# Two-layer transformer trunk with forget-gate attention, convolution, MLP and gated embeddings

A Trainium2 kernel in Tile, and a series of changes to it. Each change is traced through the code, then its result is given.

The kernel runs 512 tokens of width 1024 through two layers, each a mixer, a squared-ReLU MLP and a gated per-layer embedding; the mixer is forget-gate attention in layer 0 and a short convolution in layer 1. The fp32 operands of most matmuls are split into a high and a low F32R part, and `mm3` accumulates three products of them into one PSUM bank; in seven of its eight groups the MLP's down projection uses seven block products in place of eight. Weights stream by DMA into 14 `raws` slots, are split by Activation and by DVE or GpSimd into `pages` (70 slots), and matmul outputs rotate through 8 PSUM banks. The semaphores that tracked dependencies need are generated, while `tc.manual_schedule` keeps the written order of the named engines in a few regions. `put_off`, `need` and `prepare` decide where in the code transposes and weight splits are written among the matmuls.

## The inputs

The reference program's inputs, by name, type and shape:

~~~text
x: float32 [1, 512, 1024]
p: float32 [2, 1, 512, 256]
norm_g: float32 [2, 6, 1024]
w_attn_in: float32 [1, 1024, 3088]
b_forget: float32 [1, 16]
w_attn_out: float32 [1, 1024, 1024]
w_conv_in: float32 [1, 1024, 3072]
conv_w: float32 [1, 3, 1024]
w_conv_out: float32 [1, 1024, 1024]
w_mlp_up: float32 [2, 1024, 4096]
w_mlp_down: float32 [2, 4096, 1024]
w_ple_proj: float32 [2, 256, 1024]
w_ple_gate: float32 [2, 1024, 1024]
~~~

## The kernel

This version passes the check below.

~~~python
from contextlib import ExitStack
import concourse.bass as bass
import concourse.tile as tile
from concourse import mybir
from concourse._compat import with_exitstack
from concourse.masks import make_identity
F32 = mybir.dt.float32
F32R = mybir.dt.float32r
AF = mybir.ActivationFunctionType
ALU = mybir.AluOpType
PSUM = bass.MemoryType.PSUM
DRAM = bass.MemoryType.DRAM
P = 128
D = 1024
S = 512
H = 16
HD = 64
FF = 4096
KT = D // P
NB = S // P
EPS = 1e-6
NEG = -1e30
PUT_OFF = 46000
LAG = 2
AHEAD = 2
STACK = 6
PAGES = 70
RAWS = 14
LEAD = 1
V_CHUNKS = ((768, 272), (0, 512), (512, 256))
SOON = 8
O_SOON = 1
FEW = 4
BLOCKS = ((0, 0), (1, 0), (0, 1), (1, 1), (2, 1), (3, 1), (2, 0), (3, 0))
EARLY = 4
BY_HAND = 2
SCORED = 12
LEFT = 10
LATE = 0
WARM = 8
PLE_OFF = 34000
PRODUCTS = {
    1: ("A11", "B11"), 2: ("A12", "B21"), 3: ("S4", "B22"), 4: ("A22", "T4"),
    5: ("S1", "T1"), 6: ("S2", "T2"), 7: ("S3", "T3"),
}
STEPS = (1, 2, 4, 5, 6, 7, 3)
class Pair:
    def __init__(self, hi, lo):
        self.hi, self.lo = hi, lo
    def at(self, view):
        return Pair(view(self.hi), view(self.lo))
@with_exitstack
def trunk(ctx: ExitStack, tc, g4T, x, xT, pT, g, g0T, wv, wqk, bf, wo, wci, cw, wco, wup, wdn, wpp, wpg, out):
    nc = tc.nc
    pool = lambda name, bufs, **k: ctx.enter_context(tc.tile_pool(name=name, bufs=bufs, **k))
    consts = pool("consts", 1)
    raws = pool("raws", RAWS)
    normed = pool("normed", 1)
    pages = pool("pages", PAGES)
    small = pool("small", 8)
    psum = pool("psum", 8, space=PSUM)
    dram = pool("dram", 1, space=DRAM)
    def page(name, dtype=F32):
        return pages.tile([P, S], dtype, tag="pg", name=name)
    def bank(name):
        return psum.tile([P, S], F32, tag="ps", name=name)
    def stat(name, n=1, dtype=F32):
        return small.tile([P, n], dtype, tag=f"st{n}", name=name, bufs=32 if n == 1 else 8)
    ident = consts.tile([P, P], F32, tag="ident", name="ident")
    make_identity(nc, ident)
    junk = consts.tile([P, S], F32, tag="junk", name="junk")
    neg_half = consts.tile([P, 1], F32, tag="neg_half", name="neg_half")
    nc.gpsimd.memset(neg_half, -0.5)
    g4_cols = []
    loads, order, where, ready, fetched, begun = [], [], {}, {}, [], [0]
    derived = {}
    def plan(key, src):
        where[key] = len(order)
        order.append((key, len(loads)))
        loads.append(src)
    def plan_down(l, gr):
        at = {}
        for name, r, c in (("B11", 0, 0), ("B21", 1, 0), ("B12", 0, 1), ("B22", 1, 1)):
            for p in range(2):
                at[name, p] = len(loads)
                loads.append(wdn[l, c, 4 * gr + 2 * p + r])
        for i in STEPS:
            name = PRODUCTS[i][1]
            for p in range(2):
                where["dn", l, gr, name, p] = len(order)
                order.append((("dn", l, gr, name, p), at if name[0] == "T" else at[name, p]))
        derived[l, gr] = at
    def fetch(upto):
        while len(fetched) < min(upto, len(loads)):
            n = len(fetched)
            raw = raws.tile([P, S], F32, tag="raw", name=f"raw{n}")
            fetched.append(raw)
            src = loads[n]
            nc.sync.dma_start(raw[:, : src.shape[-1]], src)
    def derive(l, gr):
        at = derived.pop((l, gr))
        fetch(max(at.values()) + 1)
        B = {key: fetched[n][:, :S] for key, n in at.items()}
        for p in range(2):
            for name, a, b in (("T1", "B12", "B11"), ("T3", "B22", "B12"), ("T2", "B22", "T1"),
                               ("T4", "B21", "T2")):
                t = page(f"{name}_{l}_{gr}_{p}")
                derived[l, gr, name, p] = t
                B[name, p] = t[:, :S]
                nc.gpsimd.tensor_tensor(out=B[name, p], in0=B[a, p], in1=B[b, p], op=ALU.subtract)
    def prepare(upto):
        while begun[0] < min(upto, len(order)):
            n = begun[0]
            begun[0] += 1
            key, at = order[n]
            if key[0] == "dn" and key[1:3] in derived:
                derive(*key[1:3])
            hi, lo = page(f"wh{n}", F32R), page(f"wl{n}", F32R)
            if isinstance(at, dict):
                raw, eng, w = derived.pop(key[1:]), nc.gpsimd, S
            else:
                fetch(at + 1)
                raw, eng, w = fetched[at], nc.vector, loads[at].shape[-1]
                fetched[at] = None
            if key[0] == "pg":
                c = g4_cols[key[1]][:, key[3] : key[3] + 1]
                nc.scalar.mul(hi[:, :w], raw[:, :w], c)
                nc.vector.scalar_tensor_tensor(
                    out=lo[:, :w], in0=raw[:, :w], scalar=c, in1=hi[:, :w].bitcast(F32),
                    op0=ALU.mult, op1=ALU.subtract,
                )
            else:
                split(hi[:, :w], lo[:, :w], raw[:, :w], eng)
            ready[key] = Pair(hi[:, :w], lo[:, :w])
    def wide(*key, soon=SOON):
        prepare(where[key] + 1 + soon)
        return ready[key]
    def narrow(*key, k, c, soon=SOON):
        c += k % 2 * 256
        return wide(*key, k // 2, soon=soon).at(lambda u: u[:, c : c + P])
    for l in range(2):
        if l == 0:
            for c, (_, width) in enumerate(V_CHUNKS):
                for k in range(KT * width // 512 if width < 272 else KT):
                    plan(("v", c, k), wv[c][k])
            for i in range(KT):
                for j in range(4):
                    plan(("qk", i, j), wqk[i, j])
            for k in range(KT):
                for n in range(2):
                    plan(("o", n, k), wo[n, k])
        else:
            for i in range(0, KT, 2):
                for s, key in enumerate((("cu", i), ("b", i), ("cu", i + 1))):
                    for j in range(4):
                        plan((*key, j), wci[3 * (i // 2) + s, j])
            for n in range(2):
                for k in range(KT):
                    plan(("co", n, k), wco[n, k])
        for gr in range(8):
            for i in range(2):
                for j in range(4):
                    plan(("up", l, 2 * gr + i, j), wup[l, 2 * gr + i, j])
            if gr < 7:
                plan_down(l, gr)
                continue
            for n in range(2):
                for f in range(4):
                    plan(("dn", l, gr, n, f), wdn[l, n, 4 * gr + f])
        for k in range(2):
            plan(("p", l, k), pT[l, :, k, :])
        for n in range(2):
            for k in range(2):
                plan(("pp", l, n, k), wpp[l, n, k])
        for n in range(2):
            for k in range(KT):
                plan(("pg", l, n, k), wpg[l, n, k])
    streamed, later = [0], []
    def put_off(key, work, columns=PUT_OFF):
        later.append((streamed[0] + columns, key, work))
    def due():
        while later and later[0][0] <= streamed[0]:
            later.pop(0)[2]()
    def need(*keys):
        while any(k in keys for _, k, _ in later):
            later.pop(0)[2]()
    def mm3(ps, a, b, start, stop):
        nc.tensor.matmul(ps, a.hi, b.hi, start=start, stop=False)
        nc.tensor.matmul(ps, a.hi, b.lo, start=False, stop=False)
        nc.tensor.matmul(ps, a.lo, b.hi, start=False, stop=stop)
        streamed[0] += 3 * ps.shape[-1]
        due()
    def split(hi, lo, src, eng=nc.vector):
        nc.scalar.copy(hi, src)
        eng.tensor_tensor(out=lo, in0=src, in1=hi.bitcast(F32), op=ALU.subtract)
    def split_by(hi, lo, src, by):
        nc.scalar.mul(hi, src, by)
        nc.vector.scalar_tensor_tensor(
            out=lo, in0=src, scalar=by, in1=hi.bitcast(F32), op0=ALU.mult, op1=ALU.subtract
        )
    def gain(l, i):
        ts = [page(f"g{l}_{i}_{n}") for n in range(2)]
        for n in range(2):
            nc.sync.dma_start(
                ts[n][:, :S],
                g[6 * l + i : 6 * l + i + 1, n * S : (n + 1) * S].partition_broadcast(P),
            )
        return ts
    def rstd(parts, name):
        v = stat(f"{name}_v")
        nc.gpsimd.tensor_scalar(
            out=v, in0=parts[0], scalar1=parts[1], scalar2=EPS, op0=ALU.add, op1=ALU.add
        )
        return inverse_root(v, name)
    def inverse_root(v, name):
        y = stat(f"{name}_y")
        nc.gpsimd.tensor_tensor(out=y, in0=v, in1=neg_half, op=ALU.pow)
        return y
    def squares(src, name, to=junk):
        ss = stat(name)
        nc.scalar.activation(to, src, AF.Square, scale=D**-0.5, accum_out=ss)
        return ss
    def stats(t, xs, name):
        return rstd([squares(xs[n][:, :S], f"{name}_q{n}_{t}") for n in range(2)], f"{name}_r{t}")
    def scaled(t, n, xs, r, gB, name):
        h = page(f"{name}_h{t}_{n}")
        nc.vector.scalar_tensor_tensor(
            out=h[:, :S], in0=xs[n][:, :S], scalar=r, in1=gB[n][:, :S],
            op0=ALU.mult, op1=ALU.mult,
        )
        return h
    def turned(t, n, h, name):
        ps = bank(f"{name}_p{t}_{n}")
        for j in range(4):
            nc.tensor.transpose(ps[:, j * P : (j + 1) * P], h[:, j * P : (j + 1) * P], ident)
        return ps
    def keep(t, n, ps, hT):
        to = lambda h: h[:, 4 * n : 4 * n + 4, t * P : (t + 1) * P]
        split(to(hT.hi), to(hT.lo), ps.rearrange("p (j c) -> p j c", j=4))
    def pre_norm(t, xs, gB, hT, name):
        r = stats(t, xs, name)
        hs = [scaled(t, n, xs, r, gB, name) for n in range(2)]
        def turn():
            for n in range(2):
                keep(t, n, turned(t, n, hs[n], name), hT)
        put_off(t, turn)
    def turn_block(t, xs, hT, name, columns):
        def turn():
            for n in range(2):
                keep(t, n, turned(t, n, xs[n], name), hT)
        put_off(t, turn, columns)
    turned_x = Pair(
        *(normed.tile([P, KT, S], F32R, tag=f"hT{s}", name=f"hT{s}") for s in "hl")
    )
    def gained(m, gB, n, name, out=None):
        mg = page(name) if out is None else out
        nc.vector.tensor_tensor(out=mg[:, :S], in0=m, in1=gB[n][:, :S], op=ALU.mult)
        return mg
    def residual(t, mg, sums, xs, name):
        r = rstd(sums, f"{name}_r{t}")
        for n in range(2):
            nc.vector.scalar_tensor_tensor(
                out=xs[n][:, :S], in0=mg[n][:, :S], scalar=r, in1=xs[n][:, :S],
                op0=ALU.mult, op1=ALU.add,
            )
    def load_x(name, t):
        xs = [page(f"{name}{t}_{n}") for n in range(2)]
        for n in range(2):
            nc.sync.dma_start(xs[n][:, :S], x[t * P : (t + 1) * P, n * S : (n + 1) * S])
        return xs
    def tokens_of(pair, t):
        return pair.at(lambda h: h[:, t * P : (t + 1) * P])
    def tokens(pair, k, t):
        return pair.at(lambda h: h[:, k, t * P : (t + 1) * P])
    def soon(t, n):
        return FEW if n else SOON
    def mixer_out(kind, lhs, xs, gB, then, opened):
        mgs, sums = {}, {}
        for t, n in BLOCKS:
            if (t, n) == (2, 0):
                prepare(where[kind, 1, KT - 1] + 1 + SOON)
            at = (t, n) in opened
            ps = opened.pop((t, n)) if at else bank(f"{kind}{n}_{t}")
            for k in range(KT - 1 if at else 0, KT):
                mm3(ps, lhs(k, t), wide(kind, n, k, soon=soon(t, n)), k == 0, k == KT - 1)
            sums[t, n] = squares(ps, f"{kind}s{n}_{t}")
            mgs[t, n] = gained(ps, gB, n, f"{kind}m{n}_{t}")
            if (t, 1 - n) in mgs:
                residual(t, *([d.pop((t, i)) for i in range(2)] for d in (mgs, sums)), xs[t],
                         f"{kind}r")
                then(t)
    def attention(hT, first_xT, g0_col, first_x, by_hand):
        b_f = consts.tile([P, H], F32, tag="bf", name="b_f")
        vs = [[page(f"v{t}_{i}", F32R) for i in range(4)] for t in range(NB)]
        n_f = NB * H
        logit = stat("logit", n_f)
        lf = Pair(stat("lf_h", n_f, F32R), stat("lf_l", n_f, F32R))
        neg_c = dram.tile([NB, H, S], F32, tag="neg_c", name="neg_c")
        def logs():
            e, u, lg = stat("f_e", n_f), stat("f_u", n_f), stat("f_l", n_f)
            neg = stat("f_n", n_f)
            nc.vector.tensor_scalar(out=neg, in0=logit, scalar1=-1.0, scalar2=None, op0=ALU.mult)
            nc.vector.tensor_tensor(out=neg, in0=logit, in1=neg, op=ALU.min)
            nc.scalar.activation(e, neg, AF.Exp)
            nc.vector.tensor_scalar(out=u, in0=e, scalar1=1.0, scalar2=None, op0=ALU.add)
            nc.scalar.activation(lg, u, AF.Ln)
            rest, ru = stat("f_r", n_f), stat("f_ru", n_f)
            nc.vector.scalar_tensor_tensor(
                out=rest, in0=u, scalar=-1.0, in1=e, op0=ALU.add, op1=ALU.subtract
            )
            nc.vector.reciprocal(ru, u)
            nc.vector.tensor_tensor(out=rest, in0=rest, in1=ru, op=ALU.mult)
            nc.vector.tensor_tensor(out=lg, in0=lg, in1=rest, op=ALU.subtract)
            logf = stat("logf", n_f)
            nc.vector.scalar_tensor_tensor(
                out=logf, in0=logit, scalar=0.0, in1=lg, op0=ALU.min, op1=ALU.subtract
            )
            split(lf.hi, lf.lo, logf)
        def sums_of_logs(tri):
            ps_c = bank("ps_c")
            for b in range(NB):
                for half in (lf.hi, lf.lo):
                    nc.tensor.matmul(
                        ps_c[:H, b * P :], half[:, b * H : (b + 1) * H], tri[:, : S - b * P],
                        start=b == 0 and half is lf.hi, stop=b == NB - 1 and half is lf.lo,
                    )
            c_T = page("c_T")
            nc.vector.tensor_copy(c_T[:H, :S], ps_c[:H, :])
            for b in range(NB):
                n = (b + 1) * P
                t = page(f"neg_c{b}")
                nc.vector.tensor_scalar(
                    out=t[:H, :n], in0=c_T[:H, :n], scalar1=c_T[:H, b * P : b * P + 1],
                    scalar2=-1.0, op0=ALU.subtract, op1=ALU.mult,
                )
                nc.sync.dma_start(neg_c[b, :, :n], t[:H, :n])
        def keep_v(c, t, ps):
            c0, width = V_CHUNKS[c]
            n_v = min(width, D - c0)
            if n_v < width:
                nc.vector.scalar_tensor_tensor(
                    out=logit[:, t * H : (t + 1) * H], in0=ps[:, n_v:width], scalar=r0[t],
                    in1=b_f, op0=ALU.mult, op1=ALU.add,
                )
            for c1 in range(0, n_v, 256):
                src = ps[:, c1 : c1 + 256].rearrange("p (h d) -> p h d", d=HD)
                block = vs[t][(c0 + c1) // 256].rearrange("p (h r) -> p h r", r=P)
                split_by(block[:, :, :HD], block[:, :, HD:], src, r0[t])
        def values(c, t):
            ps = bank(f"v{c}_{t}")
            for k in range(KT):
                w = wide("v", c, k // 2).at(lambda u: u[:, k % 2 * 256 : k % 2 * 256 + 256])
                mm3(ps[:, :256], tokens(hT, k, t), w, k == 0, k == KT - 1)
            keep_v(c, t, ps)
        stacked, probs, outs, both = {}, {}, {}, {}
        def project(i):
            own = slice(0, HD), slice(HD, P)
            q = [page(f"q{e}_{i}", F32R) for e in range(2)]
            keys = [Pair(page(f"kh{e}_{i}", F32R), page(f"kl{e}_{i}", F32R)) for e in range(2)]
            for e in range(2):
                nc.gpsimd.memset(keys[e].lo[own[1 - e], :S].bitcast(F32), 0.0)
            for s in (1, 0):
                ps = bank(f"qk{i}_{s}")
                for k in range(KT):
                    mm3(
                        ps, narrow("qk", i, k=k, c=s * P),
                        hT.at(lambda h: h[:, k, :]), k == 0, k == KT - 1,
                    )
                    if k < KT - 1:
                        yield
                scaled_ps = page(f"qk{i}_{s}")[:, :S]
                nc.vector.tensor_tensor(out=scaled_ps, in0=ps, in1=r_row[:, :S], op=ALU.mult)
                ps = scaled_ps
                if s == 0:
                    for e in range(2):
                        hi, lo = q[e][own[e], :S], q[e][own[1 - e], :S]
                        nc.scalar.mul(hi, ps[own[e], :], HD**-0.5)
                        nc.vector.scalar_tensor_tensor(
                            out=lo, in0=ps[own[e], :], scalar=HD**-0.5, in1=hi.bitcast(F32),
                            op0=ALU.mult, op1=ALU.subtract,
                        )
                else:
                    for e in range(2):
                        split(keys[e].hi[own[e], :S], keys[e].lo[own[e], :S], ps[own[e], :])
                    for e in range(2):
                        nc.scalar.copy(keys[e].hi[own[1 - e], :S], ps[own[e], :])
                yield
            stacked[i] = q, keys
        def bias(h):
            i, e = h // 2, h % 2
            if e == 0:
                both[i] = page(f"pr{i}")
            long, rest = page(f"prl{h}"), page(f"prr{h}")
            probs[h] = [
                rest[:, 384:512], both[i][:, 256 * e : 256 * e + 256], rest[:, :384], long[:, :S],
            ]
            for b, pr in enumerate(probs[h]):
                n = (b + 1) * P
                nc.sync.dma_start(pr, neg_c[b, h : h + 1, :n].partition_broadcast(P))
                nc.gpsimd.affine_select(
                    out=pr[:, b * P : n], in_=pr[:, b * P : n], compare_op=ALU.is_ge,
                    fill=NEG, base=0, pattern=[[-1, P]], channel_multiplier=1,
                )
        def scores(i, b):
            n = (b + 1) * P
            nm = max(n, 256)
            heads = [(2 * i + e, bank(f"sc{2 * i + e}_{b}")) for e in range(2)]
            for (h, ps), at, key in zip(heads, *stacked[i]):
                for s, to in enumerate((key.hi, key.lo)):
                    nc.tensor.matmul(
                        ps[:, :nm], at[:, b * P : n], to[:, :nm], start=s == 0, stop=s == 1
                    )
            for h, ps in heads:
                pr = probs[h][b]
                nmx, sm, rs = (stat(f"{s}{h}_{b}") for s in ("nmx", "sm", "rs"))
                nc.vector.tensor_tensor_reduce(
                    out=pr, in0=ps[:, :n], in1=pr, scale=-1.0, scalar=3e38, op0=ALU.add,
                    op1=ALU.min, accum_out=nmx,
                )
                nc.scalar.activation(pr, pr, AF.Exp, bias=nmx, scale=-1.0, accum_out=sm)
                nc.vector.reciprocal(rs, sm)
                nc.gpsimd.tensor_scalar(out=pr, in0=pr, scalar1=rs, scalar2=None, op0=ALU.mult)
        weights, mixed = {}, {}
        def turn(h, j):
            ps = bank(f"pT{h}_{j}")
            for b in range(j, NB):
                nc.tensor.transpose(
                    ps[:, b * P : (b + 1) * P], probs[h][b][:, j * P : (j + 1) * P], ident
                )
            lo_q = min(j * P, S - 256)
            ph, pl = page(f"ph{h}_{j}", F32R), page(f"pl{h}_{j}", F32R)
            if lo_q < j * P:
                for z in (ph, pl):
                    nc.gpsimd.memset(z[:, lo_q : j * P].bitcast(F32), 0.0)
            split(ph[:, j * P : S], pl[:, j * P : S], ps[:, j * P :])
            weights[h, j] = (ph, pl)
        def mix(h, j):
            e = h % 2
            if j == 0:
                mixed[h] = bank(f"ps_o{h}")
                if e == 0:
                    outs[h // 2] = page(f"oT{h // 2}")
            ps_o = mixed[h]
            lo_q = min(j * P, S - 256)
            v = vs[j][h // 4][:, h % 4 * P : (h % 4 + 1) * P]
            ph, pl = weights.pop((h, j))
            nc.tensor.matmul(ps_o[:, lo_q:], v, ph[:, lo_q:S], start=j == 0, stop=False)
            nc.tensor.matmul(ps_o[:, lo_q:], v, pl[:, lo_q:S], start=False, stop=j == NB - 1)
            if j == NB - 1:
                a, b = slice(64 * e, 64 * e + 64), slice(64 - 64 * e, 128 - 64 * e)
                o2 = page(f"o2{h}")
                nc.scalar.copy(o2[a, :S], ps_o[b, :])
                nc.vector.tensor_tensor(
                    out=outs[h // 2][a, :S], in0=ps_o[a, :], in1=o2[a, :S], op=ALU.add
                )
                if e == 1:
                    complete.append(h // 2)
                    split_o()
        banks_o = {}
        oT, complete, streaming = [], [], [True]
        def split_o():
            if streaming:
                return
            if not oT:
                oT.append(turned_x)
            while complete:
                k = complete.pop(0)
                split(oT[0].hi[:, k, :], oT[0].lo[:, k, :], outs.pop(k)[:, :S])
        def out_part(ts, ks):
            streaming.clear()
            split_o()
            for k in ks:
                for t in ts:
                    for n in range(2):
                        if (t, n) not in banks_o:
                            banks_o[t, n] = bank(f"o{n}_{t}")
                        w = wide("o", n, k, soon=O_SOON)
                        mm3(banks_o[t, n], tokens(oT[0], k, t), w, k == 0, False)
                        yield
        def stream():
            for i in range(1, KT):
                yield from project(i)
            yield from out_part((0,), range(6))
            yield from out_part((1,), range(6))
            prepare(where["o", 1, KT - 1] + 1)
            yield from out_part((0, 1), (6,))
        nc.sync.dma_start(b_f, bf[0:1, :].partition_broadcast(P))
        E = mybir.EngineType
        r0 = {}
        r_row, every = page("r_row"), page("every")
        nc.gpsimd.memset(every[:, :P], 1.0)
        def begin(banks, w, width):
            a = [tokens(hT, 0, t) for t in range(NB)]
            for ts in (0, 1), (2, 3):
                for s, b in enumerate((w.hi, w.lo)):
                    for t in ts:
                        nc.tensor.matmul(banks[t][:, :width], a[t].hi, b, start=s == 0, stop=False)
            for t in range(NB):
                nc.tensor.matmul(banks[t][:, :width], a[t].lo, w.hi, start=False, stop=False)
            streamed[0] += 3 * NB * width
        def chunk(c, after):
            width = V_CHUNKS[c][1]
            banks = [bank(f"v{c}_{t}") for t in range(NB)]
            for k in range(KT):
                w = wide("v", c, k, soon=0)
                if c == 0:
                    for h in (slice(0, 256), slice(256, S)) if k == 0 else (slice(0, S),):
                        split_by(
                            hT.hi[:, k, h], hT.lo[:, k, h], first_xT[k][:, h], g0_col[:, k : k + 1]
                        )
                if c == 0 and k == 0:
                    begin(banks, w, width)
                else:
                    for t in range(NB):
                        mm3(banks[t][:, :width], tokens(hT, k, t), w, k == 0, k == KT - 1)
                after(k)
            return banks
        with tc.manual_schedule(engines={E.PE, E.DVE, E.Activation}):
            banks = {0: chunk(0, lambda k: None)}
            def between(k):
                t = k - 1
                if 0 <= t < NB:
                    r0[t] = stats(t, first_x[t], "n0")
                    nc.gpsimd.tensor_scalar(
                        out=every[:, (t + 1) * P : (t + 2) * P] if t < NB - 1 else diag[:, :P],
                        in0=ident, scalar1=r0[t], scalar2=None, op0=ALU.mult,
                    )
                if k >= NB:
                    keep_v(0, k - NB, banks[0][k - NB])
                    prepare(where["v", 2, 0] + 1 + k - NB)
            diag = page("diag")
            banks[1] = chunk(1, between)
            prepare(where["qk", 0, 0] + 2)
            spread = bank("r_row")
            for t in range(NB):
                nc.tensor.matmul(
                    spread[:, t * P : (t + 1) * P], every[:, :P],
                    every[:, (t + 1) * P : (t + 2) * P] if t < NB - 1 else diag[:, :P],
                    start=True, stop=True,
                )
            for t in range(NB):
                keep_v(1, t, banks[1][t])
            nc.scalar.copy(r_row[:, :S], spread)
        tri = page("tri", F32R)
        ones = page("ones")
        nc.gpsimd.memset(ones[:, :S], 1.0)
        nc.gpsimd.affine_select(
            out=ones[:, :S], in_=ones[:, :S], compare_op=ALU.is_ge, fill=0.0, base=0,
            pattern=[[1, S]], channel_multiplier=-1,
        )
        nc.vector.tensor_copy(tri[:, :S], ones[:, :S])
        logs()
        for t in range(NB):
            values(2, t)
            if t == 1:
                sums_of_logs(tri)
        bias(0)
        bias(1)
        for _ in project(0):
            pass
        main = stream()
        for _ in range(8):
            next(main)
        n_sc, done = 4 * H, 8
        for c in range(-SCORED, n_sc + LAG):
            if c == n_sc - BY_HAND:
                by_hand.enter_context(tc.manual_schedule(engines={E.PE}))
            last = n_sc - SCORED - 8
            share = (
                2 * (c + SCORED + 1) if c < last
                else 112 + (c - last + 1) * (28 - LEFT) // (SCORED + 7 + LAG)
            )
            while done < max(share + AHEAD, min(share + STACK, 112)):
                next(main, None)
                done += 1
            if 0 <= c < n_sc:
                turn(c // 4, c % 4)
            if c >= LAG:
                mix((c - LAG) // 4, (c - LAG) % 4)
            if c % 2 == 0 and c + SCORED < n_sc:
                scores((c + SCORED) // 8, (c + SCORED) % 8 // 2)
            for h in range(2, H):
                if c == 8 * (h // 2) - SCORED - (7 if h % 2 == 0 else 4):
                    bias(h)
        for _ in main:
            pass
        return oT[0], banks_o
    def conv(hT):
        taps = consts.tile([P, KT, 3], F32, tag="taps", name="taps")
        nc.sync.dma_start(taps, cw)
        ys = []
        def project(key, s, name, lo, hi):
            need(*range(lo // P, hi // P))
            ps = bank(name)
            for k in range(KT):
                mm3(
                    ps[:, : hi - lo], narrow(*key, k=k, c=s * P),
                    hT.at(lambda h: h[:, k, lo:hi]), k == 0, k == KT - 1,
                )
            return ps
        def gates(i, z, lo, hi):
            n = hi - lo
            c = project(("cu", i), 0, f"c{i}_{lo}", lo, hi)
            u = project(("cu", i), 1, f"u{i}_{lo}", lo, hi)
            cs = page(f"cs{i}_{lo}")
            nc.scalar.copy(cs[:, :n], c[:, :n])
            nc.vector.tensor_tensor(
                out=z[:, lo:hi], in0=u[:, :n], in1=cs[:, :n], op=ALU.mult
            )
        def finish(i, z, y, lo, hi):
            n = hi - lo
            b = project(("b", i - i % 2), i % 2, f"b{i}_{lo}", lo, hi)
            a = page(f"za{i}_{lo}")
            nc.scalar.mul(a[:, :n], z[:, lo:hi], taps[:, i, 2:3])
            for w in (1, 0):
                c = max(2 - w - lo, 0)
                nc.vector.scalar_tensor_tensor(
                    out=a[:, c:n], in0=z[:, lo + c + w - 2 : hi + w - 2],
                    scalar=taps[:, i, w : w + 1], in1=a[:, c:n], op0=ALU.mult, op1=ALU.add,
                )
            nc.vector.tensor_tensor(out=a[:, :n], in0=b[:, :n], in1=a[:, :n], op=ALU.mult)
            split(y.hi[:, lo:hi], y.lo[:, lo:hi], a[:, :n])
        for i0 in range(0, KT, 2):
            zs, both = [], []
            for i in (i0, i0 + 1):
                zs.append(page(f"z{i}"))
                both.append(Pair(page(f"yh{i}", F32R), page(f"yl{i}", F32R)))
            for lo, hi in ((0, 256), (256, 512)) if i0 == 0 else ((0, 512),):
                gates(i0, zs[0], lo, hi)
                finish(i0, zs[0], both[0], lo, hi)
                gates(i0 + 1, zs[1], lo, hi)
                need(*range(NB))
                finish(i0 + 1, zs[1], both[1], lo, hi)
            ys += both
        return lambda k, t: tokens_of(ys[k], t)
    def mlp(l, hT, xs, then, late):
        acc = {}
        def square(out, r):
            nc.scalar.activation(out, r, AF.Square)
        def up(gr, done, soon=lambda f: SOON):
            for lo, hi in ((0, 256), (256, 512)) if gr == 0 else ((0, 512),):
                n = hi - lo
                for f in range(4):
                    need(*range(lo // P, hi // P), *(range(NB) if f == 3 else ()))
                    ps = bank(f"up{l}_{gr}_{f}_{lo}")
                    for k in range(KT):
                        mm3(
                            ps[:, :n], narrow("up", l, 2 * gr + f // 2, k=k, c=f % 2 * P, soon=soon(f)),
                            hT.at(lambda h: h[:, k, lo:hi]), k == 0, k == KT - 1,
                        )
                    r = page(f"r{l}_{gr}_{f}_{lo}")
                    nc.scalar.activation(r[:, :n], ps[:, :n], AF.Relu)
                    done(f, lo, hi, r)
        def halves(gr, f, names, src, A):
            w = S // 2 * len(names)
            part = Pair(*(page(f"{names[0]}{s}{l}_{gr}_{f}", F32R) for s in "hl"))
            split(part.hi[:, :w], part.lo[:, :w], src[:, :w])
            for name, c in zip(names, (slice(0, S // 2), slice(S // 2, S))):
                A[name, f // 2] = part.at(lambda h: h[:, c])
        def quarters(gr, f, q, s, A):
            L, R = slice(0, S // 2), slice(S // 2, S)
            sums = lambda out, a, b, op: nc.gpsimd.tensor_tensor(out=out, in0=a, in1=b, op=op)
            if f % 2 == 0:
                s[f] = page(f"s34{l}_{gr}_{f}")
                sums(s[f][:, L], q[f][:, L], q[f][:, R], ALU.subtract)
                return
            left, right = q[f - 1], q[f]
            halves(gr, f, ("A12", "A22"), right, A)
            s12, s34 = page(f"s12{l}_{gr}_{f}"), s[f - 1]
            sums(s12[:, L], left[:, R], right[:, R], ALU.add)
            sums(s12[:, R], s12[:, L], left[:, L], ALU.subtract)
            sums(s34[:, R], right[:, L], s12[:, R], ALU.subtract)
            halves(gr, f, ("S1", "S2"), s12, A)
            halves(gr, f, ("S3", "S4"), s34, A)
        def down(gr, A):
            for i in STEPS:
                a_name, b_name = PRODUCTS[i]
                banks = [bank(f"dn{l}_{gr}_{i}{s}") for s in range(2)]
                for p in range(2):
                    w = wide("dn", l, gr, b_name, p)
                    for s in range(2):
                        mm3(
                            banks[s], A[a_name, p].at(lambda h: h[:, s * P : (s + 1) * P]), w,
                            p == 0, p == 1,
                        )
                for s in range(2):
                    if gr == 0:
                        acc[i, s] = page(f"acc{l}_{i}_{s}")
                        nc.scalar.copy(acc[i, s][:, :S], banks[s])
                    else:
                        a = acc[i, s][:, :S]
                        nc.vector.tensor_tensor(out=a, in0=banks[s], in1=a, op=ALU.add)
        def combine():
            for s in range(2):
                for to, i in ((2, 1), (6, 1), (7, 6), (4, 7), (6, 5), (3, 6), (5, 7)):
                    a = acc[to, s][:, :S]
                    nc.gpsimd.tensor_tensor(out=a, in0=a, in1=acc[i, s][:, :S], op=ALU.add)
            return {
                (2 * half + s, n): acc[i, s]
                for s in range(2) for i, half, n in ((2, 0, 0), (3, 0, 1), (4, 1, 0), (5, 1, 1))
            }
        for gr in range(7):
            A, s, q = {}, {}, {f: page(f"q{l}_{gr}_{f}") for f in range(4)}
            def done(f, lo, hi, r):
                square(q[f][:, lo:hi], r[:, : hi - lo])
                if lo == 0 and f % 2 == 0:
                    halves(gr, f, ("A11",), q[f], A)
                if hi == S:
                    quarters(gr, f, q, s, A)
            up(gr, done)
            down(gr, A)
        total, hs, gB = combine(), [], []
        def done(f, lo, hi, r):
            h = Pair(*(page(f"h{s}{l}_{f}", F32R) for s in "hl"))
            nc.scalar.activation(h.hi[:, :S], r[:, :S], AF.Square)
            sq = page(f"q{l}_{f}")
            square(sq[:, :S], r[:, :S])
            nc.vector.tensor_tensor(
                out=h.lo[:, :S], in0=sq[:, :S], in1=h.hi[:, :S].bitcast(F32), op=ALU.subtract
            )
            hs.append(h)
            if f == LATE:
                gB.extend(late())
        up(7, done, lambda f: SOON + 2 * f)
        for t in range(NB):
            banks = [bank(f"dn{l}_7_{t}_{n}") for n in range(2)]
            for f, n in [(f, n) for f in range(4) for n in range(2)] if t == 0 else [
                (f, n) for n in range(2) for f in range(4)
            ]:
                w = wide("dn", l, 7, n, f, soon=14)
                mm3(banks[n], tokens_of(hs[f], t), w, f == 0, f == 3)
            for n in range(2):
                a = total[t, n][:, :S]
                nc.vector.tensor_tensor(out=a, in0=banks[n], in1=a, op=ALU.add)
            fs = [total[t, n][:, :S] for n in range(2)]
            sums = [squares(f, f"fs{l}_{t}_{n}") for n, f in enumerate(fs)]
            mg = [gained(f, gB, n, None, total[t, n]) for n, f in enumerate(fs)]
            residual(t, mg, sums, xs[t], f"mr{l}")
            then(t)
    def ple(l, hT, xs, rs, gB, then):
        def proj(t, n):
            pe = bank(f"pp{l}_{n}_{t}")
            for k in range(2):
                mm3(
                    pe, tokens_of(wide("p", l, k), t),
                    wide("pp", l, n, k), k == 0, k == 1,
                )
            return pe
        def last(t, n, other, before):
            pe = proj(t, n)
            gate, e, mg, sq = (page(f"{s}_last") for s in ("gate", "e", "em", "es"))
            cut = [slice(c, c + S // 2) for c in (0, S // 2)]
            v0, v = stat("last_e"), stat("last_v")
            for c in cut:
                ps = bank(f"pg{l}_{n}_{t}_{c.start}")[:, : S // 2]
                for k in range(KT):
                    w = wide("pg", l, n, k, soon=0).at(lambda u: u[:, c])
                    mm3(ps, tokens(hT, k, t), w, k == 0, k == KT - 1)
                nc.scalar.activation(gate[:, c], ps, AF.Sigmoid, scale=rs[t])
                nc.vector.tensor_tensor(out=e[:, c], in0=pe[:, c], in1=gate[:, c], op=ALU.mult)
                if c.start == 0:
                    q = squares(e[:, c], "last_q", junk[:, c])
                    nc.gpsimd.tensor_scalar(
                        out=v0, in0=before, scalar1=q, scalar2=EPS, op0=ALU.add, op1=ALU.add
                    )
                else:
                    nc.vector.tensor_tensor_reduce(
                        out=sq[:, c], in0=e[:, c], in1=e[:, c], scale=1.0 / D, scalar=v0,
                        op0=ALU.mult, op1=ALU.add, accum_out=v,
                    )
                nc.vector.tensor_tensor(out=mg[:, c], in0=e[:, c], in1=gB[n][:, c], op=ALU.mult)
            r = inverse_root(v, "last")
            for m, at, q in ((other, 1 - n, nc.sync), (mg, n, nc.scalar)):
                to = xs[t][at][:, :S]
                nc.vector.scalar_tensor_tensor(
                    out=to, in0=m[:, :S], scalar=r, in1=to, op0=ALU.mult, op1=ALU.add
                )
                then(t, at, q)
        early = [proj(t, n) for t, n in BLOCKS[:EARLY]]
        mgs, sums = {}, {}
        for t, n in BLOCKS:
            need(t)
            if (t, n) == (2, 0):
                prepare(where["pg", l, 1, KT - 1] + 1 + SOON)
            pe = early.pop(0) if early else None
            if l == 1 and (t, n) == BLOCKS[-1]:
                last(t, n, mgs[t, 1 - n], sums[t, 1 - n])
                break
            ps = bank(f"pg{l}_{n}_{t}")
            for k in range(KT):
                w = wide("pg", l, n, k, soon=soon(t, n))
                mm3(ps, tokens(hT, k, t), w, k == 0, k == KT - 1)
            gate = page(f"gate{l}_{n}_{t}")
            nc.scalar.activation(gate[:, :S], ps, AF.Sigmoid, scale=rs[t])
            pe = pe or proj(t, n)
            e = page(f"e{l}_{n}_{t}")
            nc.vector.tensor_tensor(out=e[:, :S], in0=pe, in1=gate[:, :S], op=ALU.mult)
            sums[t, n] = squares(e[:, :S], f"es{l}_{n}_{t}")
            mgs[t, n] = gained(e[:, :S], gB, n, f"em{l}_{n}_{t}")
            if (t, 1 - n) in mgs:
                residual(t, *([d.pop((t, i)) for i in range(2)] for d in (mgs, sums)), xs[t],
                         f"er{l}")
                then(t)
    g0_col = consts.tile([P, KT], F32, tag="g0_col", name="g0_col")
    warm = page("warm")
    nc.vector.memset(warm[:, :S], 0.0)
    first_xT = [page(f"xT{k}") for k in range(KT)]
    with tc.manual_schedule(engines={mybir.EngineType.SP, mybir.EngineType.Activation}):
        nc.scalar.mul(stat("loaded"), neg_half, neg_half)
        for k in range(KT):
            fetch(k + 1)
            nc.sync.dma_start(first_xT[k][:, :S], xT[k])
            if k == 0:
                nc.sync.dma_start(g0_col, g0T)
        first_x = []
        for t in range(NB):
            fetch(KT + t + 1)
            first_x.append(load_x("xc", t))
    idle = bank("idle")
    for _ in range(WARM):
        nc.tensor.matmul(idle[:, :P], warm[:, :P], warm[:, :P], start=True, stop=True)
    kept = dram.tile([2, NB, 2, P, S], F32, tag="kept", name="kept")
    hT = turned_x
    by_hand = ExitStack()
    lhs, opened = attention(hT, first_xT, g0_col, first_x, by_hand)
    oT = lhs
    lhs = lambda k, t: tokens(oT, k, t)
    kind = "o"
    xs = [load_x("xb", t) for t in range(NB)]
    for l in range(2):
        if l == 1:
            lhs, kind, opened = conv(hT), "co", {}
        g1, g2 = gain(l, 1), gain(l, 2)
        hT = turned_x
        mixer_out(
            kind, lhs, xs, g1, lambda t: pre_norm(t, xs[t], g2, hT, f"n2{l}"), opened
        )
        by_hand.close()
        h2 = hT
        hT = turned_x
        rs = {}
        for t in range(NB):
            for n in range(2):
                nc.sync.dma_start(kept[l, t, n], xs[t][n][:, :S])
        def late():
            for t in range(NB):
                for n in range(2):
                    xs[t][n] = page(f"xd{l}_{t}_{n}")
                    nc.sync.dma_start(xs[t][n][:, :S], kept[l, t, n])
            g3 = gain(l, 3)
            g4_cols.append(consts.tile([P, KT], F32, tag=f"g4_{l}", name=f"g4_{l}"))
            nc.sync.dma_start(g4_cols[l], g4T[l])
            return g3
        def summed(t):
            turn_block(t, xs[t], hT, f"n4{l}", PLE_OFF)
            rs[t] = stats(t, xs[t], f"n4{l}")
        mlp(l, h2, xs, summed, late)
        h4 = hT
        g5 = gain(l, 5)
        if l == 0:
            g0 = gain(1, 0)
            hT = turned_x
            then = lambda t: pre_norm(t, xs[t], g0, hT, "n0b")
        else:
            def then(t, only=None, queue=nc.sync):
                for n in range(2) if only is None else (only,):
                    queue.dma_start(
                        out[t * P : (t + 1) * P, n * S : (n + 1) * S], xs[t][n][:, :S]
                    )
        ple(l, h4, xs, rs, g5, then)
def layout(x, p, norm_g, w_attn_in, b_forget, w_attn_out, w_conv_in, conv_w, w_conv_out,
           w_mlp_up, w_mlp_down, w_ple_proj, w_ple_gate):
    import numpy as np
    def tiles(w, k, c):
        K, C = w.shape
        t = w.reshape(K // (P * k), k, P, C // c, c).transpose(3, 0, 2, 1, 4)
        return t.reshape(C // c, K // (P * k), P, k * c)
    wa = np.asarray(w_attn_in)[0]
    g4T = np.asarray(norm_g)[:, 4].reshape(2, KT, P).transpose(0, 2, 1)
    got = {"x": np.asarray(x)[0], "g": np.asarray(norm_g).reshape(12, D)}
    got["pT"] = np.asarray(p)[:, 0].reshape(2, S, 2, P).transpose(0, 3, 2, 1)
    for c, (c0, w) in enumerate(V_CHUNKS):
        got[f"wv{c}"] = tiles(wa[:, 2 * D + c0 : 2 * D + c0 + w], 2 if w == 256 else 1, w)[0]
    qk = np.concatenate(
        [wa[:, :D].reshape(D, KT, P), wa[:, D : 2 * D].reshape(D, KT, P)], axis=2
    ).reshape(D, 2 * D)
    got["wqk"] = tiles(qk, 2, 256)
    got["bf"] = np.asarray(b_forget)
    got["xT"] = got["x"].reshape(S, KT, P).transpose(1, 2, 0)
    got["g0T"] = np.asarray(norm_g)[0, 0].reshape(KT, P).T
    got["g4T"] = g4T
    got["wo"] = tiles(np.asarray(w_attn_out)[0], 1, S)
    b, c, u = (np.asarray(w_conv_in)[0].reshape(D, 3, KT // 2, 2, P)[:, s] for s in range(3))
    ci = np.stack([c[:, :, 0], u[:, :, 0], b[:, :, 0], b[:, :, 1], c[:, :, 1], u[:, :, 1]], axis=2)
    got["wci"] = tiles(ci.reshape(D, 3 * D), 2, 256)
    got["cw"] = np.asarray(conv_w)[0].reshape(3, KT, P).transpose(2, 1, 0)
    got["wco"] = tiles(np.asarray(w_conv_out)[0], 1, S)
    up, dn = np.asarray(w_mlp_up), np.asarray(w_mlp_down)
    got["wup"] = np.stack([tiles(up[l], 2, 256) for l in range(2)])
    got["wdn"] = np.stack([tiles(dn[l], 1, S) for l in range(2)])
    got["wpp"] = np.stack([tiles(np.asarray(w_ple_proj)[l], 1, S) for l in range(2)])
    got["wpg"] = np.stack([tiles(np.asarray(w_ple_gate)[l], 1, S) for l in range(2)])
    return {k: np.ascontiguousarray(v) for k, v in got.items()}
def kernel(**inputs):
    import concourse.bacc as bacc
    from concourse.bass_utils import run_bass_kernel_spmd
    arrays = layout(**inputs)
    nc = bacc.Bacc("TRN2", target_bir_lowering=False, num_devices=1)
    aps = {
        n: nc.dram_tensor(f"in_{n}", a.shape, mybir.dt.from_np(a.dtype), kind="ExternalInput").ap()
        for n, a in arrays.items()
    }
    aps["wv"] = [aps.pop(f"wv{c}") for c in range(3)]
    out = nc.dram_tensor("out_0", (S, D), F32, kind="ExternalOutput").ap()
    with tile.TileContext(nc, schedule_with_timeline_sim=True) as tc:
        trunk(tc, **aps, out=out)
    r = run_bass_kernel_spmd(nc, [{f"in_{n}": a for n, a in arrays.items()}], core_ids=[0])
    return r.results[0]["out_0"].reshape(1, S, D)
~~~

## The check

Each version is built for the chip and then run in the instruction-level simulator with its race detector on. The run must end, and the outputs must be finite and agree with the reference within bounds. A version can fail by a data race (a PSUM bank conflict among them), a semaphore race, a deadlock, NaN or inf, wrong values, a read of memory that it has not written, or a refusal by the build. The simulator fills memory that was never written with NaN and refuses most reads of bytes that still belong to an earlier tile. Tile gives a tile its slot at its first write; tiles of one tag take their slots in the order in which the code first writes them, while other ready work may be reordered; a deadlock over slots is found when the kernel is built.

## Change 1, to the kernel above

~~~diff
--- before.py
+++ after.py
@@ -502,17 +502,11 @@
             width = V_CHUNKS[c][1]
             banks = [bank(f"v{c}_{t}") for t in range(NB)]
             for k in range(KT):
+                if c == 0:
+                    split_by(hT.hi[:, k, :], hT.lo[:, k, :], first_xT[k][:, :S], g0_col[:, k : k + 1])
                 w = wide("v", c, k, soon=0)
-                if c == 0:
-                    for h in (slice(0, 256), slice(256, S)) if k == 0 else (slice(0, S),):
-                        split_by(
-                            hT.hi[:, k, h], hT.lo[:, k, h], first_xT[k][:, h], g0_col[:, k : k + 1]
-                        )
-                if c == 0 and k == 0:
-                    begin(banks, w, width)
-                else:
-                    for t in range(NB):
-                        mm3(banks[t][:, :width], tokens(hT, k, t), w, k == 0, k == KT - 1)
+                for t in range(NB):
+                    mm3(banks[t][:, :width], tokens(hT, k, t), w, k == 0, k == KT - 1)
                 after(k)
             return banks
         with tc.manual_schedule(engines={E.PE, E.DVE, E.Activation}):
~~~

The change removes the call to `begin`, so in the first value chunk each row of `hT` is split whole, before its weight is prepared, and multiplied through `mm3`. Two things are to be checked: whether `split_by` placed ahead of `wide` leaves the hand-ordered PE, DVE and Activation streams free of a circular wait, and whether each `banks[t]` is started once, at `k == 0`, and receives all three products.

Trip `k` of chunk 0 gives Activation `nc.scalar.mul` into `hT.hi[:, k, :]`, then `nc.scalar.copy` for the weight; DVE follows with both low parts, and PE with 12 matmuls. Activation waits only on the loads of `first_xT[k]`, `g0_col` and the raw weight, DVE on those and on Activation of the same trip, PE on both. The loads wait on no engine: 12 raws sit in 14 slots, and 1 `warm`, 8 `xT`, 8 `xc`, 1 `every` and 16 weight pages make 34 of 70. Every wait leads back towards a load, so neither order of the two splits closes a circle.

Each `banks[t]` is `[P, S]` F32, one whole 2 KiB bank; with `idle` they take 5 of 8. For each `t`, `mm3` runs at `k` = 0 to 7 with hi·hi, hi·lo and lo·hi, 24 matmuls. Only the first has `start` true, clearing that bank's written bits and overwriting 272 columns; the other 23 add, and only the last has `stop`. Every `tokens(hT, k, t)` lies inside the row just split, so each sum is complete and started once.

Verdict: it passes the check.

Result: the version passed the check.

## Change 2, on top of change 1

~~~diff
--- before.py
+++ after.py
@@ -37,7 +37,7 @@
 SCORED = 12
 LEFT = 10
 LATE = 0
-WARM = 8
+WARM = 16
 PLE_OFF = 34000
 PRODUCTS = {
     1: ("A11", "B11"), 2: ("A12", "B21"), 3: ("S4", "B22"), 4: ("A22", "T4"),
@@ -207,7 +207,7 @@
             )
         return ts
     def rstd(parts, name):
-        v = stat(f"{name}_v")
+        v, y = stat(f"{name}_v"), stat(f"{name}_y")
         nc.gpsimd.tensor_scalar(
             out=v, in0=parts[0], scalar1=parts[1], scalar2=EPS, op0=ALU.add, op1=ALU.add
         )
@@ -489,15 +489,6 @@
         r0 = {}
         r_row, every = page("r_row"), page("every")
         nc.gpsimd.memset(every[:, :P], 1.0)
-        def begin(banks, w, width):
-            a = [tokens(hT, 0, t) for t in range(NB)]
-            for ts in (0, 1), (2, 3):
-                for s, b in enumerate((w.hi, w.lo)):
-                    for t in ts:
-                        nc.tensor.matmul(banks[t][:, :width], a[t].hi, b, start=s == 0, stop=False)
-            for t in range(NB):
-                nc.tensor.matmul(banks[t][:, :width], a[t].lo, w.hi, start=False, stop=False)
-            streamed[0] += 3 * NB * width
         def chunk(c, after):
             width = V_CHUNKS[c][1]
             banks = [bank(f"v{c}_{t}") for t in range(NB)]
@@ -800,12 +791,10 @@
     nc.vector.memset(warm[:, :S], 0.0)
     first_xT = [page(f"xT{k}") for k in range(KT)]
     with tc.manual_schedule(engines={mybir.EngineType.SP, mybir.EngineType.Activation}):
-        nc.scalar.mul(stat("loaded"), neg_half, neg_half)
+        nc.scalar.dma_start(g0_col, g0T)
         for k in range(KT):
+            (nc.scalar if k < 2 else nc.sync).dma_start(first_xT[k][:, :S], xT[k])
             fetch(k + 1)
-            nc.sync.dma_start(first_xT[k][:, :S], xT[k])
-            if k == 0:
-                nc.sync.dma_start(g0_col, g0T)
         first_x = []
         for t in range(NB):
             fetch(KT + t + 1)
~~~

The change deletes the unused `begin`, raises `WARM`, names a second tile `y` in `rstd`, drops the `loaded` product, and issues `g0_col` and two `first_xT` loads from `nc.scalar`. Two things are to be checked: whether the `y` of `rstd`, which nothing writes, holds no slot of its tag, and whether the loads on the hand-ordered Activation queue land before `split_by` reads `first_xT` and `g0_col`.

In `rstd`, `y` is bound by `stat(f"{name}_y")` and then left alone: `nc.gpsimd.tensor_scalar` writes `v`, and `return inverse_root(v, name)` makes its own `y`, which the `ALU.pow` instruction writes. A slot of the 32 under `st1` is given at a first write, so the outer `y` takes none, and each call still uses one slot for `v` and one for the inner `y`. `begin` had no caller left, and nothing read `loaded`.

Activation issues `g0_col`, `xT0` and `xT1` first, and SP issues `xT2` to `xT7` among the raws. Queue order alone would not cover the data: the Trainium skill's page "DMA: Bandwidth & Descriptors" makes the full semaphore count the proof that a load has landed. `split_by` reads both tiles through tracked accesses, so its Activation and DVE instructions each wait for that count. The loads go to fresh slots, wait on nothing, and precede those instructions in Activation's order, so the wait ends. The 16 warm matmuls rewrite `idle`, which no instruction reads.

Verdict: it passes the check.

Result: the version passed the check.

## Change 3, on top of change 2

~~~diff
--- before.py
+++ after.py
@@ -207,7 +207,7 @@
             )
         return ts
     def rstd(parts, name):
-        v, y = stat(f"{name}_v"), stat(f"{name}_y")
+        v = stat(f"{name}_v")
         nc.gpsimd.tensor_scalar(
             out=v, in0=parts[0], scalar1=parts[1], scalar2=EPS, op0=ALU.add, op1=ALU.add
         )
@@ -755,12 +755,16 @@
                     )
                 nc.vector.tensor_tensor(out=mg[:, c], in0=e[:, c], in1=gB[n][:, c], op=ALU.mult)
             r = inverse_root(v, "last")
-            for m, at, q in ((other, 1 - n, nc.sync), (mg, n, nc.scalar)):
-                to = xs[t][at][:, :S]
-                nc.vector.scalar_tensor_tensor(
-                    out=to, in0=m[:, :S], scalar=r, in1=to, op0=ALU.mult, op1=ALU.add
-                )
-                then(t, at, q)
+            a, b = cut
+            for eng, m, at, c, q in (
+                (nc.gpsimd, mg, n, a, nc.sync), (nc.vector, other, 1 - n, slice(0, S), nc.sync),
+                (nc.vector, mg, n, b, nc.scalar),
+            ):
+                to = xs[t][at][:, c]
+                eng.scalar_tensor_tensor(
+                    out=to, in0=m[:, c], scalar=r, in1=to, op0=ALU.mult, op1=ALU.add
+                )
+                then(t, at, c, q)
         early = [proj(t, n) for t, n in BLOCKS[:EARLY]]
         mgs, sums = {}, {}
         for t, n in BLOCKS:
@@ -845,10 +849,10 @@
             hT = turned_x
             then = lambda t: pre_norm(t, xs[t], g0, hT, "n0b")
         else:
-            def then(t, only=None, queue=nc.sync):
-                for n in range(2) if only is None else (only,):
-                    queue.dma_start(
-                        out[t * P : (t + 1) * P, n * S : (n + 1) * S], xs[t][n][:, :S]
+            def then(t, n=None, c=slice(0, S), q=nc.sync):
+                for n in range(2) if n is None else (n,):
+                    q.dma_start(
+                        out[t * P : (t + 1) * P, n * S + c.start : n * S + c.stop], xs[t][n][:, c]
                     )
         ple(l, h4, xs, rs, g5, then)
 def layout(x, p, norm_g, w_attn_in, b_forget, w_attn_out, w_conv_in, conv_w, w_conv_out,
~~~

The change drops the spare `y` in `rstd` and divides the final residual of `last` into three pieces, one on `nc.gpsimd`, each stored by a `then` that takes a column slice. Two things are to be checked: whether the build accepts `scalar_tensor_tensor` on `nc.gpsimd` with these operands, and whether the slices passed to `then` cover every column of `xs[t]` and `out` exactly once.

While the program is being built, `ple` with `l` = 1 reaches `BLOCKS[-1]`, `(3, 0)`, and calls `last`. There `cut` unpacks to `a` = 0:256 and `b` = 256:512, and the first tuple of the new loop is `(nc.gpsimd, mg, n, a, nc.sync)`. Its `eng.scalar_tensor_tensor` reads `mg`, `r` and `xs[3][0]`, all in SBUF, so the ban on PSUM for GpSimd is met. The instruction itself is the trouble: two tensor streams and a per-partition scalar under two ALU operations form an operation of the Vector engine, among whose instructions the Trainium skill's page "VectorE: DVE Perf Modes" lists `scalar_tensor_tensor`. Pool has no such instruction, so this first piece cannot be encoded for its engine.

The slices are sound. With `n` = 0, the pieces of `mg` cover columns 0:256 and 256:512, and `other` covers `xs[3][1]`, columns 512:1024 of `out`; the defaults of `then` store whole halves for the other three `t`. Coverage is exact, but the build stops at the first tuple, before any of these three stores is made.

Verdict: the build refuses it.

Result: the version was refused by the build.

~~~text
ValueError: I-13382: Engine Pool is invalid for TensorScalarPtr instruction. Must be DVE. A scalar_tensor_tensor runs only on the Vector engine (DVE), and the compiler refuses the program. Use nc.vector.scalar_tensor_tensor
  line 903, in kernel: trunk(tc, **aps, out=out)
  line 857, in trunk: ple(l, h4, xs, rs, g5, then)
  line 776, in ple: last(t, n, mgs[t, 1 - n], sums[t, 1 - n])
  line 764, in last: eng.scalar_tensor_tensor(
~~~

## Change 4, on top of change 2

~~~diff
--- before.py
+++ after.py
@@ -731,36 +731,6 @@
                     wide("pp", l, n, k), k == 0, k == 1,
                 )
             return pe
-        def last(t, n, other, before):
-            pe = proj(t, n)
-            gate, e, mg, sq = (page(f"{s}_last") for s in ("gate", "e", "em", "es"))
-            cut = [slice(c, c + S // 2) for c in (0, S // 2)]
-            v0, v = stat("last_e"), stat("last_v")
-            for c in cut:
-                ps = bank(f"pg{l}_{n}_{t}_{c.start}")[:, : S // 2]
-                for k in range(KT):
-                    w = wide("pg", l, n, k, soon=0).at(lambda u: u[:, c])
-                    mm3(ps, tokens(hT, k, t), w, k == 0, k == KT - 1)
-                nc.scalar.activation(gate[:, c], ps, AF.Sigmoid, scale=rs[t])
-                nc.vector.tensor_tensor(out=e[:, c], in0=pe[:, c], in1=gate[:, c], op=ALU.mult)
-                if c.start == 0:
-                    q = squares(e[:, c], "last_q", junk[:, c])
-                    nc.gpsimd.tensor_scalar(
-                        out=v0, in0=before, scalar1=q, scalar2=EPS, op0=ALU.add, op1=ALU.add
-                    )
-                else:
-                    nc.vector.tensor_tensor_reduce(
-                        out=sq[:, c], in0=e[:, c], in1=e[:, c], scale=1.0 / D, scalar=v0,
-                        op0=ALU.mult, op1=ALU.add, accum_out=v,
-                    )
-                nc.vector.tensor_tensor(out=mg[:, c], in0=e[:, c], in1=gB[n][:, c], op=ALU.mult)
-            r = inverse_root(v, "last")
-            for m, at, q in ((other, 1 - n, nc.sync), (mg, n, nc.scalar)):
-                to = xs[t][at][:, :S]
-                nc.vector.scalar_tensor_tensor(
-                    out=to, in0=m[:, :S], scalar=r, in1=to, op0=ALU.mult, op1=ALU.add
-                )
-                then(t, at, q)
         early = [proj(t, n) for t, n in BLOCKS[:EARLY]]
         mgs, sums = {}, {}
         for t, n in BLOCKS:
@@ -768,9 +738,8 @@
             if (t, n) == (2, 0):
                 prepare(where["pg", l, 1, KT - 1] + 1 + SOON)
             pe = early.pop(0) if early else None
-            if l == 1 and (t, n) == BLOCKS[-1]:
-                last(t, n, mgs[t, 1 - n], sums[t, 1 - n])
-                break
+            if pe is None and l == 1 and (t, n) == BLOCKS[-1]:
+                pe = proj(t, n)
             ps = bank(f"pg{l}_{n}_{t}")
             for k in range(KT):
                 w = wide("pg", l, n, k, soon=soon(t, n))
@@ -845,9 +814,9 @@
             hT = turned_x
             then = lambda t: pre_norm(t, xs[t], g0, hT, "n0b")
         else:
-            def then(t, only=None, queue=nc.sync):
-                for n in range(2) if only is None else (only,):
-                    queue.dma_start(
+            def then(t):
+                for n in range(2):
+                    nc.sync.dma_start(
                         out[t * P : (t + 1) * P, n * S : (n + 1) * S], xs[t][n][:, :S]
                     )
         ple(l, h4, xs, rs, g5, then)
~~~

The change deletes `last`, sends the final block of `ple` through the common loop with `proj` called ahead of the gate's matmuls, and reduces `then` to one argument. Two things are to be checked: whether the final block's `pe` and `ps` obtain PSUM slots without a circular wait, and whether `mgs` and `sums` hold both halves when `residual` and `then(t)` run for the last `t`.

For `(3, 0)` with `l` = 1, the four `early` banks have been popped, so `pe = proj(t, n)` writes one bank with two `mm3` calls, and then `ps` takes another for its eight. In `ple`, 4 early banks, 1 for each of the first four blocks and 2 for each of the last four make 16 tiles over 8 slots, besides the put-off turns. A bank is released by its block's `Sigmoid` or `e` product, or by `keep` for a turn, and each of these depends only on instructions written before it. No release of an older bank waits for block `(3, 0)`, so its two banks are granted in written order. Its weights are the two `p` tiles and those of half 0, all split for earlier blocks.

Block `(3, 1)` is the sixth and leaves its entries in `mgs` and `sums`. The eighth block adds `(3, 0)` to both before testing `(t, 1 - n) in mgs`, so the pops find indices 0 and 1, and `residual` updates both halves of `xs[3]`. The remaining call is `then(t)`, which fits the one-argument form and stores both halves.

Verdict: it passes the check.

Result: the version passed the check.

## Change 5, on top of change 2

~~~diff
--- before.py
+++ after.py
@@ -755,12 +755,16 @@
                     )
                 nc.vector.tensor_tensor(out=mg[:, c], in0=e[:, c], in1=gB[n][:, c], op=ALU.mult)
             r = inverse_root(v, "last")
-            for m, at, q in ((other, 1 - n, nc.sync), (mg, n, nc.scalar)):
-                to = xs[t][at][:, :S]
-                nc.vector.scalar_tensor_tensor(
-                    out=to, in0=m[:, :S], scalar=r, in1=to, op0=ALU.mult, op1=ALU.add
-                )
-                then(t, at, q)
+            a, b = cut
+            for eng, m, at, c, q in (
+                (nc.gpsimd, mg, n, a, nc.sync), (nc.vector, other, 1 - n, slice(0, S), nc.sync),
+                (nc.vector, mg, n, b, nc.scalar),
+            ):
+                to = xs[t][at][:, c]
+                eng.scalar_tensor_tensor(
+                    out=to, in0=m[:, c], scalar=r, in1=to, op0=ALU.mult, op1=ALU.add
+                )
+                then(t, at, c, q)
         early = [proj(t, n) for t, n in BLOCKS[:EARLY]]
         mgs, sums = {}, {}
         for t, n in BLOCKS:
@@ -845,10 +849,10 @@
             hT = turned_x
             then = lambda t: pre_norm(t, xs[t], g0, hT, "n0b")
         else:
-            def then(t, only=None, queue=nc.sync):
-                for n in range(2) if only is None else (only,):
-                    queue.dma_start(
-                        out[t * P : (t + 1) * P, n * S : (n + 1) * S], xs[t][n][:, :S]
+            def then(t, n=None, c=slice(0, S), q=nc.sync):
+                for n in range(2) if n is None else (n,):
+                    q.dma_start(
+                        out[t * P : (t + 1) * P, n * S + c.start : n * S + c.stop], xs[t][n][:, c]
                     )
         ple(l, h4, xs, rs, g5, then)
 def layout(x, p, norm_g, w_attn_in, b_forget, w_attn_out, w_conv_in, conv_w, w_conv_out,
~~~

The change divides the final residual of `last` into three pieces, the first on `nc.gpsimd` and two on `nc.vector`, and gives `then` a column slice. Two things are to be checked: whether `scalar_tensor_tensor` issued from `nc.gpsimd` is an instruction the build accepts for that engine, and whether each store in `then` reads only columns of `xs[t][n]` already updated, covering `out` completely.

The loop in `last` takes its engine from a tuple, and the first tuple names `nc.gpsimd` with `mg`, `n` and the slice `a`, 0:256. The call made on it is `eng.scalar_tensor_tensor(` with `op0=ALU.mult` and `op1=ALU.add`: `m` times the per-partition `r`, plus a second tensor `to`. The Trainium skill's page "VectorE: DVE Perf Modes" counts `scalar_tensor_tensor` among the Vector engine's instructions, and it is encoded for that engine only. Pool's operands here are legal SBUF tiles, but the operation is not one Pool has. `last` is reached at `(3, 0)` of layer 1, so the illegal instruction is part of every build.

Each `then(t, at, c, q)` follows the update of the same `xs[t][at][:, c]`, and the tracked read-after-write makes the store wait for it. The three stores take `out` columns 0:256, 512:1024 and 256:512 of rows 384 to 511, which is all 1024 once. That place holds, yet the first tuple's instruction is rejected while the program is built, and nothing after it is traced.

Verdict: the build refuses it.

Result: the version was refused by the build.

~~~text
ValueError: I-13429: Engine Pool is invalid for TensorScalarPtr instruction. Must be DVE. A scalar_tensor_tensor runs only on the Vector engine (DVE), and the compiler refuses the program. Use nc.vector.scalar_tensor_tensor
  line 903, in kernel: trunk(tc, **aps, out=out)
  line 857, in trunk: ple(l, h4, xs, rs, g5, then)
  line 776, in ple: last(t, n, mgs[t, 1 - n], sums[t, 1 - n])
  line 764, in last: eng.scalar_tensor_tensor(
~~~
